# A multi-layer transformer with SwiGLU, several attention kinds, pooling and modulation

A Trainium2 kernel in Tile, and a series of changes to it. Each change is traced through the code, then its result is given.

The residual stream lives in eight `x` tiles, and each layer adds into them. `unit` loads a weight block by a sync-queue DMA into `raw`, and ScalarE and VectorE split it into `whi` and `wlo`, so that `mm3` sums three float32r matmuls per product in PSUM. Each layer opens its own PSUM and SBUF pools, which reuse the bytes of closed pools, and Tile makes a new tile wait until earlier tiles on its bytes are released by their last reader. During the `swiglu` layers, `tick` pops one entry of `extra` at a time: `load` fetches an `adaw` tile in the open phase's pool and `gather` reduces it, with `left` counting the ticks of the phase. After three `swiglu` layers `context` refills `extra` with the work of the second stream.

## The inputs

The reference program's inputs, by name, type and shape:

~~~text
x: float32 [1, 512, 1024]
ffn1_norm: float32 [2, 1024]
ffn1_w_gate: float32 [2, 1024, 2816]
ffn1_w_up: float32 [2, 1024, 2816]
ffn1_w_down: float32 [2, 2816, 1024]
ffn2_norm: float32 [2, 1024]
ffn2_w_gate: float32 [2, 1024, 2816]
ffn2_w_up: float32 [2, 1024, 2816]
ffn2_w_down: float32 [2, 2816, 1024]
mix_norm: float32 [2, 1024]
ev_w_in: float32 [1, 1024, 2840]
ev_w_out: float32 [1, 1024, 1024]
nsa_cmp_pos_k: float32 [1, 32, 64]
nsa_cmp_pos_v: float32 [1, 32, 64]
nsa_cmp_k_w1: float32 [1, 2048, 128]
nsa_cmp_k_w2: float32 [1, 128, 64]
nsa_cmp_v_w1: float32 [1, 2048, 128]
nsa_cmp_v_w2: float32 [1, 128, 64]
mla_w_in: float32 [1, 1024, 416]
mla_q_norm: float32 [1, 256]
mla_kv_norm: float32 [1, 128]
mla_w_uq: float32 [1, 256, 1536]
mla_w_ukv: float32 [1, 128, 2048]
mla_w_out: float32 [1, 1024, 1024]
final_norm: float32 [1024]
c_2: float32 [1, 1024]
ctx_2: float32 [1, 256, 1024]
c_ctx_2: float32 [1024]
ada_w_2: float32 [2, 1024, 6144]
ada_b_2: float32 [2, 6144]
norm_w_2: float32 [2, 2, 1024]
pool_w_2: float32 [1, 4, 256, 256]
pool_b_2: float32 [1, 1024]
pool_scale_2: float32 [1, 1024]
attn_w_qkv_2: float32 [1, 1024, 1536]
attn_q_gain_2: float32 [1, 128]
attn_k_gain_2: float32 [1, 128]
attn_w_o_2: float32 [1, 1024, 1024]
ret_w_in_2: float32 [0, 1024, 6144]
ret_decay_logit_2: float32 [0, 2, 4]
ret_gn_w_2: float32 [0, 2048]
ret_w_out_2: float32 [0, 2048, 1024]
ffn_w_up_2: float32 [2, 1024, 5632]
ffn_conv_w_2: float32 [2, 3, 5632]
ffn_conv_b_2: float32 [2, 5632]
ffn_w_down_2: float32 [2, 2816, 1024]
~~~

## The kernel

This version passes the check below. Parts that the changes do not touch are left out, as marked.

~~~python
import math
from contextlib import ExitStack, contextmanager
import numpy as np
import concourse.bacc as bacc
import concourse.bass as bass
import concourse.tile as tile
from concourse import mybir
from concourse.bass_utils import run_bass_kernel_spmd
F32 = mybir.dt.float32
F32R = mybir.dt.float32r
BF = mybir.dt.bfloat16
I32 = mybir.dt.int32
AF = mybir.ActivationFunctionType
OP = mybir.AluOpType
AX = mybir.AxisListType
PSUM = bass.MemoryType.PSUM
D, S, C, FF = 1024, 512, 256, 2816
KD = D // 128
KF = FF // 128
NB = S // 128
EPS = 1e-6
NEG = -1e30
PARTS = ((0, 8), (8, 16), (16, 22))
EV_GROUPS = (
# ... lines 25 to 31 left out
EV_W = tuple(sum(n for _, n in g) for g in EV_GROUPS)
def _rope_np(theta, pos, dims):
    inv = (np.float32(theta) ** (-np.arange(0, dims, 2, dtype=np.float32) / np.float32(dims))).astype(np.float32)
    ang = pos.astype(np.float32)[:, None] * inv[None, :]
    return np.cos(ang).astype(np.float32), np.sin(ang).astype(np.float32)
def _by_block(t):
    return np.ascontiguousarray(t.reshape(NB, 128, -1).transpose(1, 0, 2))
# ... lines 39 to 78 left out
def _cols(v):
    return np.asarray(v).reshape(-1, 128).T
COLS = {}
# ... lines 82 to 89 left out
def _ktiles(w):
    return w.reshape(w.shape[0] // 128, 128, w.shape[1])
def _up(wa, wb):
    k, n = wa.shape
    a = wa.reshape(KD, 128, n // 128, 128).transpose(2, 1, 0, 3)
    b = wb.reshape(KD, 128, n // 128, 128).transpose(2, 1, 0, 3)
    return np.ascontiguousarray(np.stack([a, b], 2)).reshape(n // 128, 128, 2048)
def _pairs(w, k0, k1):
    n = w.shape[1]
    t = w[k0 * 128:k1 * 128].reshape(k1 - k0, 128, n // 256, 2, 128).transpose(2, 1, 3, 0, 4)
    return np.ascontiguousarray(t).reshape(n // 256, 128, 2 * (k1 - k0) * 128)
def _down(w):
    out = np.zeros((12, 128, 2048), w.dtype)
    for i, (k0, k1) in enumerate(PARTS):
        out[4 * i:4 * i + 4, :, :2 * (k1 - k0) * 128] = _pairs(w, k0, k1)
    return out
# ... lines 106 to 114 left out
def pack(i):
# ... lines 116 to 157 left out
    pk, pv = (i[f"nsa_cmp_pos_{n}"][0].reshape(16, 2, 64).transpose(1, 2, 0).reshape(128, 16) for n in "kv")
    cols = [("f1", i["ffn1_norm"]), ("f2", i["ffn2_norm"]), ("mix", i["mix_norm"]), ("fin", i["final_norm"]),
            ("nw", i["norm_w_2"]), ("pb", i["pool_b_2"]), ("psc", i["pool_scale_2"]), ("ab", i["ada_b_2"]),
            ("mq", i["mla_q_norm"]), ("mkv", i["mla_kv_norm"]),
# ... lines 162 to 166 left out
class Net:
    def __init__(self, tc, aps, ctx):
        self.tc, self.nc, self.a, self.ctx = tc, tc.nc, aps, ctx
        nc = self.nc
        self.cst = ctx.enter_context(tc.tile_pool(name="cst", bufs=1))
        self.wp = ctx.enter_context(tc.tile_pool(name="wp", bufs=1))
        self.act = ctx.enter_context(tc.tile_pool(name="act", bufs=1))
        self.extra, self.left = [], 0
        self.cols = self.cst.tile([128, aps["cols"].shape[1]], F32, name="cols")
        nc.scalar.dma_start(self.cols, aps["cols"])
        self.x = [self.cst.tile([128, S], F32, name=f"x{k}") for k in range(KD)]
        self.raw0 = self.wp.tile([128, 2048], F32, name="raw", tag="raw", bufs=2)
        for k in range(KD):
            nc.sync.dma_start(self.x[k], aps["xT"][:, k])
            if k in (1, 7):
                at = 1024 * (k // 4)
                nc.sync.dma_start(self.raw0[:, at:at + 1024], aps["up"][0, 0, :, at:at + 1024])
        self.ident = self.cst.tile([128, 128], F32, name="ident")
        nc.sync.dma_start(self.ident, aps["ident"])
        causal = self.act.tile([128, 128], F32, name="causal", tag="dg", bufs=2)
        nc.sync.dma_start(causal, aps["causal"])
        self.identr = self.cst.tile([128, 128], F32R, name="identr")
        self.identb = self.cst.tile([128, 128], BF, name="identb")
        self.maskb = self.cst.tile([128, 128], BF, name="maskb")
        def tables():
            nc.vector.tensor_copy(self.identr, self.ident)
            nc.vector.tensor_copy(self.identb, self.ident)
            nc.vector.tensor_copy(self.maskb, causal)
        self.tables = tables
        self.ones = self.cst.tile([128, 128], F32, name="ones")
        nc.vector.memset(self.ones, 1.0)
        self.mean = self.cst.tile([128, 1], F32, name="mean")
        nc.vector.memset(self.mean, 1.0 / D)
    def col(self, name, i, n=1):
        at, w = COLS[name]
        assert i + n <= w
        return self.cols[:, at + i:at + i + n]
    @contextmanager
    def phase(self, name, **banks):
        with self.psum(name, **banks):
            with self.sbuf(name) as tp:
                yield tp
    @contextmanager
    def psum(self, name, **banks):
        with self.tc.tile_pool(name=name + "_ps", bufs=1, space=PSUM, reuse_waits="tile") as ps:
            self.ps, self.banks = ps, banks
            yield ps
    @contextmanager
    def sbuf(self, name):
        with self.tc.tile_pool(name=name + "_sb", bufs=1, reuse_waits="tile") as tp:
            self.tp = tp
            yield tp
    def bank(self, tag, name=None, dt=F32, n=512):
        return self.ps.tile([128, n], dt, name=name or tag, tag=tag, bufs=self.banks[tag])
    def tmp(self, tag, bufs, n=512, dt=F32, shape=None, name=None):
        return self.tp.tile(shape or [128, n], dt, name=name or tag, tag=tag, bufs=bufs)
    def raw(self, src, n=2048):
        t = self.wp.tile([128, 2048], F32, name="raw", tag="raw", bufs=2)
        self.nc.sync.dma_start(t[:, :n], src)
        return t
    def half(self, raw):
        nc = self.nc
        m = raw.shape[1]
        h = self.wp.tile([128, 1024], F32R, name="whi", tag="whi", bufs=3)
        l = self.wp.tile([128, 1024], F32R, name="wlo", tag="wlo", bufs=3)
        nc.scalar.copy(h[:, :m], raw)
        nc.vector.tensor_tensor(l[:, :m], raw, h[:, :m], op=OP.subtract)
        return h, l
    def unit(self, src, n=2048, chunk=1024):
        raw = self.raw(src, n)
        return [self.half(raw[:, at:min(at + chunk, n)]) for at in range(0, n, chunk)], chunk
    @staticmethod
    def blk(u, at, n=128):
        u, chunk = u
        h, l = u[at // chunk]
        at %= chunk
        assert at + n <= chunk
        return h[:, at:at + n], l[:, at:at + n]
    def mm3(self, ps, w, x, start, stop):
        mm = self.nc.tensor.matmul
        mm(ps, w[0], x[0], start=start, stop=False)
        mm(ps, w[0], x[1], start=False, stop=False)
        mm(ps, w[1], x[0], start=False, stop=stop)
    def split(self, h, l, src, scale=None):
        nc = self.nc
        if scale is None:
            nc.scalar.copy(h, src)
            nc.vector.tensor_tensor(l, src, h, op=OP.subtract)
        else:
            nc.scalar.activation(h, src, AF.Copy, scale=scale)
            nc.vector.scalar_tensor_tensor(l, src, scale, h, op0=OP.mult, op1=OP.subtract)
    def rsqrt(self, y, v, tmp):
        nc = self.nc
        nc.vector.tensor_scalar(tmp.bitcast(I32), v.bitcast(I32), 1, None, op0=OP.logical_shift_right)
        nc.vector.tensor_scalar(y.bitcast(I32), tmp.bitcast(I32), -1.0, float(0x5F3759DF), op0=OP.mult, op1=OP.add)
        for _ in range(3):
            nc.vector.tensor_tensor(tmp, y, y, op=OP.mult)
            nc.vector.scalar_tensor_tensor(tmp, tmp, -0.5, v, op0=OP.mult, op1=OP.mult)
            nc.vector.scalar_tensor_tensor(y, tmp, 1.5, y, op0=OP.add, op1=OP.mult)
    def pair(self, k):
        h = self.act.tile([128, S], F32R, name="xh", tag=f"xh{k}")
        l = self.act.tile([128, S], F32R, name="xl", tag=f"xl{k}")
        return h, l
    def squares(self, ss, k, src, scale=1.0):
        nc = self.nc
        if k == 0:
            nc.scalar.activation(ss, src, AF.Square, scale=scale)
        else:
            q = self.act.tile([128, S], F32, name="sq", tag="sq", bufs=2)
            n = src.shape[1]
            nc.scalar.activation(q[:, :n], src, AF.Square, scale=scale)
            nc.vector.tensor_tensor(ss, ss, q[:, :n], op=OP.add)
    def newss(self, n=S):
        t = self.act.tile([128, S], F32, name="ss", tag="ss", bufs=2)
        return t[:, :n]
    def scaled(self, g):
        xs, ss = [None] * KD, []
        def split(k):
            xs[k] = self.pair(k)
            self.split(*xs[k], self.x[k], g(k))
        def sq(k):
            if not ss:
                ss.append(self.newss())
            self.squares(ss[0], k, self.x[k])
        return (xs, ss), split, sq
    def meansq(self, ss, tag="ps", rows=D):
        nc = self.nc
        n = ss.shape[1] // 128
        ps = self.bank(tag, "pr")
        for b in range(n):
            nc.tensor.matmul(ps[:, b:b + 1], ss[:, b * 128:b * 128 + 128], self.mean, start=True, stop=True)
        v = self.act.tile([128, 16], F32, name="rv", tag="rv", bufs=4)
        return ps[:, 0:n], v, n
    def rnorm(self, ss, tag="ps"):
        nc = self.nc
        ps, v, n = self.meansq(ss, tag)
        nc.vector.tensor_scalar(v[:, 0:n], ps, EPS, None, op0=OP.add)
        self.rsqrt(v[:, 4:4 + n], v[:, 0:n], v[:, 8:8 + n])
        return v[:, 4:4 + n]
    def roots(self, ss, ss2):
        nc = self.nc
        r1 = self.rnorm(ss)
        ps, v, n = self.meansq(ss2)
        nc.vector.tensor_tensor(v[:, 0:n], ps, r1, op=OP.mult)
        nc.vector.tensor_tensor(v[:, 0:n], v[:, 0:n], r1, op=OP.mult)
        nc.vector.tensor_scalar(v[:, 0:n], v[:, 0:n], EPS, None, op0=OP.add)
        self.rsqrt(v[:, 4:4 + n], v[:, 0:n], v[:, 8:8 + n])
        nc.vector.tensor_tensor(v[:, 12:12 + n], v[:, 4:4 + n], r1, op=OP.mult)
        return r1, v[:, 12:12 + n]
    def spread(self, r, tag="ps", name="R"):
        nc = self.nc
        n = r.shape[1]
        ps = self.bank(tag, "pR")
        for b in range(n):
            dg = self.act.tile([128, 128], F32, name="dg", tag="dg", bufs=2)
            nc.vector.tensor_scalar(dg, self.ident, r[:, b:b + 1], None, op0=OP.mult)
            nc.tensor.matmul(ps[:, b * 128:b * 128 + 128], self.ones, dg, start=True, stop=True)
        R = self.tmp(name, 1)
        nc.scalar.copy(R[:, :n * 128], ps[:, :n * 128])
        return R[:, :n * 128]
    def swiglu(self, f, op, after, first=None):
        nc = self.nc
        xs, ss = op
        with self.phase(f"ffn{f}", ps=8):
            R = None
            wait = []
            self.left = KF + 6
            def evac(j, pg, pu):
                gt = self.tmp("gt", 3)
                nc.vector.tensor_tensor(gt, pg, R, op=OP.mult)
                nc.scalar.activation(gt, gt, AF.Silu)
                ut = self.tmp("ut", 3)
                nc.vector.tensor_tensor(ut, pu, R, op=OP.mult)
                nc.vector.tensor_tensor(ut, ut, gt, op=OP.mult)
                h = self.tmp("ah", 10, dt=F32R)
                l = self.tmp("al", 10, dt=F32R)
                self.split(h, l, ut)
                al.append((h, l))
            for i, (k0, k1) in enumerate(PARTS):
                al = []
                for j in range(k0, k1):
                    if j == 0 and first is not None:
                        u = first[0]
                    else:
                        u = self.unit(self.a["up"][f, j])
                    pg, pu = self.bank("ps", "pg"), self.bank("ps", "pu")
                    steps = [(p, o, k) for p, o in ((pg, 0), (pu, 1024)) for k in range(KD)]
                    if j == 0 and first is None:
                        steps.sort(key=lambda t: t[2])
                    for p, o, k in steps:
                        self.mm3(p, self.blk(u, o + k * 128), xs[k], k == 0, k == KD - 1)
                    if j == 0 and first is not None:
                        first[1]()
                    if j == 0:
                        r = self.rnorm(ss[0])
                        wait = [(j, pg, pu)]
                        self.tick()
                        continue
                    if j == 1:
                        R = self.spread(r)
                        evac(*wait[0])
                    evac(j, pg, pu)
                    if j < k1 - 1:
                        self.tick()
                n = k1 - k0
                for m2 in range(4):
                    u = self.unit(self.a["down"][f, 4 * i + m2, :, :2 * n * 128], 2 * n * 128)
                    pd = [self.bank("ps", "pd") for _ in range(2)]
                    steps = [(mm, k) for mm in range(2) for k in range(n)]
                    if m2 == 0:
                        steps.sort(key=lambda t: t[1] >= n - 2)
                    for mm, k in steps:
                        self.mm3(pd[mm], self.blk(u, (mm * n + k) * 128), al[k], k == 0, k == n - 1)
                    for mm, ps in enumerate(pd):
                        m = 2 * m2 + mm
                        nc.vector.scalar_tensor_tensor(self.x[m], ps, 0.5, self.x[m], op0=OP.mult, op1=OP.add)
                        if i == 2:
                            for fn in after:
                                fn(m)
                    if i < 2 or m2 == 0:
                        self.tick()
            self.totals()
    def tick(self):
        self.left -= 1
        if self.extra:
            for fn in self.extra.pop(0)[1:]:
                fn()
        if self.extra and self.left and self.extra[0][0] is not None:
            self.extra[0][0]()
    def residual(self, src, moving, after, late, gate=None):
        nc = self.nc
        for m2 in range(4):
            u = self.unit(src[m2])
            for mm in range(2):
                m = 2 * m2 + mm
                ps = self.bank("s", "pd")
                for k in range(KD):
                    self.mm3(ps, self.blk(u, (mm * KD + k) * 128), moving[k], k == 0, k == KD - 1)
                g = 1.0 if gate is None else gate(m)
                nc.vector.scalar_tensor_tensor(self.x[m], ps, g, self.x[m], op0=OP.mult, op1=OP.add)
                for fn in after:
                    fn(m)
        for fn in late:
            for m in range(KD):
                fn(m)
    def rope(self, view, half, tab):
        nc = self.nc
        h = view.shape[1]
        w = 2 * half
        t = self.tmp("ropet", 2, shape=[128, h, w], name="rt")
        u = self.tmp("ropeu", 2, shape=[128, h, w], name="ru")
        def tb(a, b):
            return tab[:, None, a:b].to_broadcast([128, h, b - a])
        nc.vector.tensor_tensor(t, view, tb(0, w), op=OP.mult)
        nc.vector.tensor_tensor(u[:, :, 0:half], view[:, :, half:w], tb(w, w + half), op=OP.mult)
        nc.vector.tensor_tensor(u[:, :, half:w], view[:, :, 0:half], tb(w + half, 2 * w), op=OP.mult)
        nc.vector.tensor_tensor(view, t, u, op=OP.add)
    def project(self, units, n, xs, evac, nb=NB, tag="s"):
        ps = {}
        for half in range(2):
# ... lines 427 to 486 left out
    def store(self, p):
        def done(bank):
            self.o[p] = self.pair(p)
            self.split(*self.o[p], bank)
        return done
    def dup_transpose(self, src, n, dst, b):
        nc = self.nc
        for c0 in range(0, n, 4):
# ... lines 495 to 501 left out
    def even(self, op, after, late):
# ... lines 503 to 505 left out
        SC = 0.125
        self.o = [None] * KD
        with self.phase("ev", s=4, t=2, o=2) as keep:
            rp = keep.tile([128, NB, 32], F32, name="rp")
            nc.scalar.dma_start(rp, a["ropep"])
            cneg = keep.tile([128, NB, 32], F32, name="cneg")
            nc.scalar.dma_start(cneg, a["cmpneg"])
            cone = keep.tile([128, NB, 32], F32, name="cone")
            nc.scalar.dma_start(cone, a["cmpone"])
            gates = keep.tile([128, NB, 24], F32, name="gates")
            VN = [keep.tile([128, 256], F32, name=f"vn{b}") for b in range(NB)]
            tq, tk, tv = [[keep.tile([128, 512], F32, name=f"t{n}{b}") for b in range(NB)] for n in "qkv"]
            kcT = keep.tile([128, 2, 32], F32, name="kcT")
            VB = keep.tile([128, 2, 2, 128], F32, name="VB")
            nc.vector.memset(VB, 0.0)
            QT = [keep.tile([128, 2, S], F32R, name="QT", tag="QT", bufs=4) for _ in range(4)]
            KT = [keep.tile([128, 2, 2, S], F32R, name="KT", tag="KT", bufs=2) for _ in range(2)]
# ... lines 523 to 525 left out
                def scale_into(dst, ps, b, n=512):
                    nc.scalar.activation(dst, ps[:, :n], AF.Copy, scale=r[:, b:b + 1])
# ... lines 528 to 535 left out
                def ev1(b, ps):
                    g1[b] = self.tmp("g1", 4)
                    scale_into(g1[b], ps, b)
                    v = g1[b].rearrange("p (h d) -> p h d", d=64)
                    self.rope(v[:, :, 0:16], 8, rp[:, b])
                def ev2(b, ps):
                    scale_into(VN[b], ps, b, 256)
                    nc.scalar.activation(gates[:, b], ps[:, 256:280], AF.Copy, scale=r[:, b:b + 1])
                def ev3(b, ps):
                    scale_into(tq[b], ps, b)
                    self.rope(tq[b].rearrange("p (h d) -> p h d", d=64)[:, :, 0:16], 8, rp[:, b])
                def ev4(b, ps):
                    scale_into(tk[b], ps, b)
                    self.rope(tk[b].rearrange("p (h d) -> p h d", d=64)[:, :, 0:16], 8, rp[:, b])
                def ev5(b, ps):
                    scale_into(tv[b], ps, b)
                def units(g):
                    n = EV_W[g]
                    return [a["evin"][2 * g + i, :, :4 * n] for i in range(2)]
# ... lines 555 to 635 left out
            with self.sbuf("ev_b") as tp:
                dl = self.act.tile([128, 512], F32, name="dl", tag="sq", bufs=2)
                nc.scalar.dma_start(dl, a["dil"])
                dmask = [tp.tile([128, 640], F32R, name=f"dm{i}") for i in range(2)]
# ... lines 640 to 678 left out
                def causal_qk(q, kh, kl):
                    def qk(s, i, n):
                        qb = q[:, i * 128:i * 128 + 128]
                        nc.tensor.matmul(s[:, :n], qb, kh[:, :n], start=True, stop=False)
                        nc.tensor.matmul(s[:, :n], qb, kl[:, :n], start=False, stop=False)
                        nc.tensor.matmul(s[:, i * 128:i * 128 + 128], self.identb, self.maskb, start=False, stop=True)
                    return qk
# ... lines 686 to 697 left out
                    def done(bank, p=p, g=g):
                        nc.tensor.matmul(bank, VB[:, g, p % 2], PTc[g], start=False, stop=True)
                        self.store(p)(bank)
# ... lines 701 to 709 left out
                def prep(p):
                    qt = keep.tile([128, 2, S], F32R, name="QT", tag="QT", bufs=4)
                    kt = keep.tile([128, 2, 2, S], F32R, name="KT", tag="KT", bufs=2)
# ... lines 713 to 738 left out
    def mla(self, op, after, late):
# ... lines 740 to 744 left out
        with self.phase("ml", s=4, t=2, o=2) as keep:
            rm = keep.tile([128, NB, 64], F32, name="rm")
            nc.scalar.dma_start(rm, a["ropem"])
            kr = keep.tile([128, NB, 2, 32], F32R, name="kr")
            cT = [[keep.tile([128, S], F32R, name=f"cT{c}{hl}") for hl in range(2)] for c in range(3)]
# ... lines 750 to 779 left out
                def at(c, b):
                    return tuple(x[:, b * 128:b * 128 + 128] for x in cT[c])
# ... lines 782 to 821 left out
                    def fn(s, i, n):
                        big = job[p]
                        qb = slice(i * 128, i * 128 + 128)
                        mm = nc.tensor.matmul
                        mm(s[:, :n], big[:, 0, 0, hh, qb], big[:, 1, 0, hh, :n], start=True, stop=False)
                        mm(s[:, :n], big[:, 0, 1, hh, qb], big[:, 1, 0, hh, :n], start=False, stop=False)
                        mm(s[:, :n], big[:, 0, 0, hh, qb], big[:, 1, 1, hh, :n], start=False, stop=False)
                        mm(s[:, qb], self.identb, self.maskb, start=False, stop=True)
# ... lines 830 to 843 left out
            self.residual(a["mlaout"], self.o, after, late)
    def silu_small(self, dst, src):
        nc = self.nc
        nc.scalar.activation(dst, src, AF.Silu)
    def ada_setup(self, pool):
        nc = self.nc
        self.sc = [self.cst.tile([128, KD], F32, name=f"silu{i}") for i in range(2)]
        for i, n in enumerate(("c", "cc")):
            nc.scalar.activation(self.sc[i], self.col(n, 0, KD), AF.Silu)
        self.mod = [self.cst.tile([128, 48], F32, name=f"mod{i}") for i in range(4)]
        parts = {}
        sel = self.cst.tile([128, 32], F32, name="sel")
        nc.scalar.dma_start(sel, self.a["sel"])
        raws = {}
        def load(l, j):
            raws[l, j] = self.tmp("adaw", 1, 2048)
            nc.sync.dma_start(raws[l, j], self.a["adaw"][l, j])
        def gather(l, j, c):
            if (l, j) not in raws:
                load(l, j)
            raw = raws[l, j]
            acc = self.tmp("adaacc", 2, 256)
            for k in range(KD):
                w = raw[:, 256 * k:256 * k + 256]
                s = self.sc[c][:, k:k + 1]
                if k == 0:
                    nc.vector.tensor_scalar(acc, w, s, None, op0=OP.mult)
                else:
                    nc.vector.scalar_tensor_tensor(acc, w, s, acc, op0=OP.mult, op1=OP.add)
            t = self.tmp("adat", 1, 256)
            nc.vector.transpose(t, acc)
            if (l, c) not in parts:
                parts[l, c] = [self.tmp("adapart", 4, 192), j, j]
            p = parts[l, c]
            p[2] = j + 1
            nc.vector.reduce_sum(p[0][:, 8 * j:8 * j + 8], t.rearrange("p (b j) -> p b j", j=32), axis=AX.X)
        def totals():
            for (l, c), (p, j0, j1) in parts.items():
                ps = self.bank("ps", "pa")
                r = p.rearrange("p (c q) -> p q c", q=4)
                lo, hi = 2 * j0, 2 * j1
                for q in range(4):
                    nc.tensor.matmul(ps[32 * q:32 * q + 32, lo:hi], sel, r[:, q, lo:hi], start=True, stop=True,
                                     tile_position=(0, 32 * q))
                nc.vector.tensor_tensor(self.mod[2 * l + c][:, lo:hi], ps[:, lo:hi],
                                        self.col("ab", 48 * l + lo, hi - lo), op=OP.add)
            parts.clear()
        self.totals = totals
        for l in range(2):
            for j in range(24):
                self.extra.append((lambda l=l, j=j: load(l, j), lambda l=l, j=j: gather(l, j, 0)))
                if l == 0 or j < 8:
                    self.extra.append((None, lambda l=l, j=j: gather(l, j, 1)))
    def mods(self, i, j):
        return lambda k: self.mod[i][:, 8 * j + k:8 * j + k + 1]
    def gain(self, name, l, j, i, extra=None):
        nc = self.nc
        t = self.cst.tile([128, KD], F32, name=name)
        nc.vector.scalar_tensor_tensor(t, self.mod[i][:, 8 * j:8 * j + 8], 1.0, self.col("nw", l * KD, KD),
                                       op0=OP.add, op1=OP.mult)
        if extra is not None:
            nc.vector.tensor_tensor(t, t, extra, op=OP.mult)
        return lambda k: t[:, k:k + 1]
# ... lines 907 to 914 left out
    def cpair(self, k):
        return [self.cp.tile([128, C], F32R, name=f"c{n}", tag=f"c{n}{k}") for n in "hl"]
    def pool_operand(self, k, x, R, A, sh, dst):
# ... lines 918 to 936 left out
        self.split(dst[0], dst[1], s[:, :n])
    def pool_out(self, ops, n, sg, bsg, resid, after):
        nc = self.nc
        u = self.unit(self.a["poolw"])
# ... lines 941 to 949 left out
    def pool_gains(self, name, i):
        nc = self.nc
        t = self.cst.tile([128, 2, KD], F32, name=name)
        nc.vector.tensor_tensor(t[:, 0], self.mod[i][:, 16:24], self.col("psc", 0, KD), op=OP.mult)
        nc.vector.tensor_tensor(t[:, 1], t[:, 0], self.col("pb", 0, KD), op=OP.mult)
        return (lambda m: t[:, 0, m:m + 1]), (lambda m: t[:, 1, m:m + 1])
    def ssq(self, src):
        ss = []
        def sq(k):
            if not ss:
                n = src[k].shape[1]
                ss.append(self.newss() if n == S else self.cp.tile([128, n], F32, name="css", tag="css", bufs=2))
            self.squares(ss[0], k, src[k])
        return ss, sq
    def conv_ffn(self, l, streams, after):
        nc = self.nc
        with self.phase(f"cf{l}", ps=8):
            W = sum(st["n"] for st in streams)
# ... lines 968 to 1013 left out
    def context(self):
        nc = self.nc
        a = self.a
        self.cps = ExitStack()
        self.cp = cp = self.cps.enter_context(
            self.tc.tile_pool(name="second", bufs=1, reuse_waits="tile", side="right"))
        self.ctx_tiles = ctx = [cp.tile([128, C], F32, name=f"ctx{k}") for k in range(KD)]
        self.edge = cp.tile([128, 64], F32, name="edge")
        self.hc = hc = [None] * KD
        box = {}
        def load():
            for k in range(KD):
                nc.sync.dma_start(ctx[k], a["ctxT"][:, k])
            nc.sync.dma_start(self.edge, a["edge"])
            box["g1"] = self.gain("cg1", 0, 1, 1)
            box["g2"] = self.gain("cg2", 1, 4, 1)
            box["sg"] = self.pool_gains("csg", 1)
        def stats():
            cs, sq = self.ssq(ctx)
            for k in range(KD):
                sq(k)
            box["ss"] = cs[0]
        def root():
            box["r"] = self.rnorm(box["ss"])
        def wide():
            box["R"] = self.spread(box["r"], name="Rc")
            box["ops"] = []
        def operand(k):
            box["ops"].append(self.cpair(k))
            self.pool_operand(k, ctx[k], box["R"], box["g1"](k), self.mods(1, 0)(k), box["ops"][k])
        def mix():
            self.pool_out(box["ops"], C, *box["sg"], ctx, ())
        def mod(k):
            hc[k] = self.cpair(k)
            self.modulate(hc[k], ctx[k], box["R"], box["g2"](k), self.mods(1, 3)(k))
        def shift():
            w = self.raw(a["poolw"])
            ps = [self.bank("ps", "psh") for _ in range(2)]
            for g in range(4):
                for k in range(2):
                    nc.tensor.matmul(ps[g // 2][0:1, 256 * (g % 2):256 * (g % 2) + 256], self.mods(0, 0)(2 * g + k),
                                     w[:, (2 * g + k) * 256:(2 * g + k) * 256 + 256], start=k == 0, stop=k == 1)
            row = self.tmp("shrow", 1, 1024)
            for i in range(2):
                nc.scalar.copy(row[0:1, 512 * i:512 * i + 512], ps[i][0:1])
            box["row"] = row
        def shift2():
            self.shw = cp.tile([128, 1024], F32, name="shw")
            for i in range(2):
                ps = self.bank("ps", "psb")
                nc.tensor.matmul(ps, self.ones[0:1, :], box["row"][0:1, 512 * i:512 * i + 512], start=True, stop=True)
                nc.scalar.copy(self.shw[:, 512 * i:512 * i + 512], ps)
        self.extra = [(None, load), (None, stats), (None, root), (None, wide)]
        self.extra += [(None, lambda k=k: operand(k)) for k in range(KD)]
        self.extra += [(None, mix), (None, stats), (None, root), (None, wide)]
        self.extra += [(None, lambda k=k: mod(k), lambda k=k: mod(k + 1)) for k in range(0, KD, 2)]
        self.extra += [(None, shift), (None, shift2)]
    def second(self, op, fin):
        nc = self.nc
        a = self.a
        assert not self.extra
        if True:
            xa, ss1 = op
            ctx, hc = self.ctx_tiles, self.hc
            gf = self.col("fin", 0, KD)
            cg3 = self.gain("cg3", 2, 1, 3)
            x2 = self.gain("xg2", 1, 4, 0)
# ... lines 1081 to 1083 left out
            with self.phase("pool", ps=8) as tp:
                band = tp.tile([128, 12, 144], F32, name="band")
                nc.scalar.dma_start(band, a["band"].rearrange("p (v n) -> p v n", v=12))
                u = self.unit(a["poolw"])
                zt = [tp.tile([128, 1024], F32, name=f"z{b}") for b in range(NB)]
                r1 = None
                for half in range(2):
                    zp = [self.bank("ps", "pz") for _ in range(NB)]
                    for g in (2 * half, 2 * half + 1):
                        for b in range(NB):
                            for k in range(2):
                                x = tuple(t[:, b * 128:b * 128 + 128] for t in xa[2 * g + k])
                                self.mm3(zp[b][:, 256 * (g % 2):256 * (g % 2) + 256], x,
                                         self.blk(u, (2 * g + k) * 256, 256), k == 0, k == 1)
                    if half == 0:
                        for b in range(NB):
                            nc.scalar.copy(zt[b][:, 0:512], zp[b])
                r1, v = self.roots(ss1[0], fin[0])
                for half, z in ((0, zt), (1, zp)):
                    for b in range(NB):
                        nc.vector.scalar_tensor_tensor(zt[b][:, 512 * half:512 * half + 512], z[b][:, 0:512], v[:, b:b + 1],
                                                       self.shw[:, 512 * half:512 * half + 512],
                                                       op0=OP.mult, op1=OP.add)
                R1 = self.spread(r1, name="Rb")
                xs_, sq = self.ssq(self.x)
                y = []
                for m in range(KD):
                    t = self.tmp("xr", 2)
                    nc.vector.tensor_tensor(t, self.x[m], R1, op=OP.mult)
                    nc.scalar.activation(self.x[m], t, AF.Identity, bias=bsg(m), scale=gf[:, m:m + 1])
                    ps = self.bank("ps", "pp")
                    parts = [(b, 128 * b, 128 * b + 128) for b in range(NB)]
                    parts += [(b, 128 * b + 128, 128 * b + 136) for b in range(NB - 1)]
                    parts += [(b, 128 * b - 8, 128 * b) for b in range(1, NB)]
                    for i, (b, lo, hi) in enumerate(parts):
                        vr, o = 3 * (m // 2) + (0, 1, 1, 2)[b], max(0, 128 * b - 8)
                        nc.tensor.matmul(ps[:, lo:hi], zt[b][:, 128 * m:128 * m + 128], band[:, vr, lo - o:hi - o],
                                         start=i == 0, stop=i == len(parts) - 1)
                    nc.vector.scalar_tensor_tensor(self.x[m], ps, sg(m), self.x[m], op0=OP.mult, op1=OP.add)
                    sq(m)
                R = self.spread(self.rnorm(xs_[0]))
                hx = []
                for k in range(KD):
                    hx.append(self.pair(k))
                    self.modulate(hx[k], self.x[k], R, x2(k), self.mods(0, 3)(k))
            if self.stop == 7:
                return self.cps.close()
            cs, csq = self.ssq(ctx)
            xs_, xsq = self.ssq(self.x)
            self.conv_ffn(0, [dict(n=C, xs=hc, res=ctx, gate=self.mods(1, 5), after=(csq,)),
                              dict(n=S, xs=hx, res=self.x, gate=self.mods(0, 5), after=(xsq,))], ())
            if self.stop == 8:
                return self.cps.close()
            with self.phase("an", ps=8):
                R = self.spread(self.rnorm(cs[0]))
                hc = []
                for k in range(KD):
                    hc.append(self.cpair(k))
                    self.modulate(hc[k], ctx[k], R, cg3(k), self.mods(3, 0)(k))
                R = self.spread(self.rnorm(xs_[0]))
                hx = []
                for k in range(KD):
                    hx.append(self.pair(k))
                    self.modulate(hx[k], self.x[k], R, x3(k), self.mods(2, 0)(k))
            xs_, sq = self.ssq(self.x)
# ... lines 1149 to 1151 left out
            with self.phase("fn", ps=8):
                R = self.spread(self.rnorm(xs_[0]))
                hx = []
                for k in range(KD):
                    hx.append(self.pair(k))
                    self.modulate(hx[k], self.x[k], R, x4(k), self.mods(2, 3)(k))
            def out(m):
                nc.sync.dma_start(a["out_0_dram"][:, m], self.x[m])
            self.conv_ffn(1, [dict(n=S, xs=hx, res=self.x, gate=self.mods(2, 5), after=(out,))], ())
    def axial(self, view, tab):
# ... lines 1162 to 1189 left out
    def attend(self, hx, hc, after):
# ... lines 1191 to 1194 left out
        NK = S + C
        with self.sbuf("at") as keep, ExitStack() as self.ctx2:
            ra = keep.tile([128, NB, 256], F32, name="ra")
            nc.scalar.dma_start(ra, a["ropea"])
            gn = keep.tile([128, 256], F32, name="gn")
            nc.scalar.dma_start(gn, a["gains"].to_broadcast([128, 256]))
            KT = [keep.tile([128, 2, NK], F32R, name=f"KTa{i}") for i in range(2)]
            VT = [[keep.tile([128, 256], F32R, name=f"va{b}{i}") for i in range(2)] for b in range(6)]
# ... lines 1203 to 1211 left out
            with self.psum("ata", s=6, t=2):
                def evkv(b, ps):
                    kt[b] = keep.tile([128, 256], F32, name=f"kt{b}")
                    nc.scalar.copy(kt[b], ps[:, 0:256])
                    self.split(VT[b][0], VT[b][1], ps[:, 256:512])
# ... lines 1217 to 1230 left out
                qpool = self.ctx2.enter_context(self.tc.tile_pool(name="atq", bufs=1, reuse_waits="tile"))
                QT = [[qpool.tile([128, 4, S], F32R, name=f"QTa{g}{i}") for i in range(2)] for g in range(2)]
                with self.sbuf("ata"):
                    def postkv():
                        self.head_norm([kt[b] for b in range(6)], 2, gn[:, 128:256])
                        for b in range(6):
                            if b < NB:
                                self.axial(kt[b].rearrange("p (h d) -> p h d", h=2), ra[:, b])
                            turn(kt[b], 2, KT, 128 * b)
                    qt = {}
                    def evq(g):
                        def fn(b, ps):
                            qt[g, b] = self.tmp("qt", 5)
                            nc.scalar.copy(qt[g, b], ps)
                        return fn
                    def postq(g):
                        self.head_norm([qt[g, b] for b in range(NB)], 4, gn[:, 0:128])
                        for b in range(NB):
                            self.axial(qt[g, b].rearrange("p (h d) -> p h d", h=4), ra[:, b])
                            turn(qt[g, b], 4, QT[g], 128 * b)
# ... lines 1251 to 1255 left out
            with self.psum("atb", s=2, t=2, o=2), self.sbuf("atb") as tp:
# ... lines 1257 to 1271 left out
                def turnp(u):
# ... lines 1273 to 1276 left out
                    for lo, hi in ((0, 4), (4, 6)):
                        t = self.bank("t", "pt")
                        for j in range(lo, hi):
                            nc.tensor.transpose(t[:, (j - lo) * 128:(j - lo) * 128 + 128],
                                                u["p"][:, j * 128:j * 128 + 128], self.ident)
                        c = (i % 2) * 128
                        d = [z[:, lo:hi, c:c + 128] for z in self.pt]
                        self.split(d[0], d[1], t[:, :(hi - lo) * 128].rearrange("p (j t) -> p j t", j=hi - lo))
                def values(u):
                    h, i = u["h"], u["i"]
# ... lines 1287 to 1290 left out
                    for j in range(6):
                        v = tuple(z[:, 128 * g:128 * g + 128] for z in VT[j])
                        self.mm3(ob, v, tuple(z[:, j] for z in u["pt"]), j == 0, j == 5)
                    if i == 3:
                        self.store(h)(self.obank)
                units = [dict(h=h, i=i) for h in range(8) for i in range(NB)]
                n = len(units)
                for k in range(n + 3):
                    if k < n:
# ... lines 1300 to 1302 left out
                    v = k - 3
                    if 0 <= v < n and v % 2 == 1:
                        values(units[v])
            with self.psum("atc", s=8):
                self.residual(a["awo"], self.o, after, (), gate=self.mods(2, 2))
def emit(tc, aps, stop=None):
    with ExitStack() as ctx:
        net = Net(tc, aps, ctx)
        net.stop = stop
        nc = tc.nc
        def norm(name, l):
            return lambda k: net.col(name, l * KD + k)
        op, f, q = net.scaled(norm("f1", 0))
        halves = []
        for k in range(KD):
            f(k)
            if k in (1, 7):
                halves.append(net.half(net.raw0[:, 1024 * (k // 4):1024 * (k // 4) + 1024]))
        def rest():
            for k in range(KD):
                q(k)
            net.tables()
            net.ada_setup(None)
        def steps(op):
            nxt, f, q = net.scaled(norm("mix", 0))
            yield net.swiglu(0, op, (f, q), ((halves, 1024), rest))
            op = nxt
            nxt, f, q = net.scaled(norm("f2", 0))
            yield net.even(op, (q,), (f,))
            op = nxt
            nxt, f, q = net.scaled(norm("f1", 1))
            yield net.swiglu(1, op, (f, q))
            op = nxt
            nxt, f, q = net.scaled(norm("mix", 1))
            yield net.swiglu(2, op, (f, q))
            op = nxt
            nxt, f, q = net.scaled(norm("f2", 1))
            yield net.mla(op, (q,), (f,))
            op = nxt
            net.context()
            gx = net.gain("xg1", 0, 1, 0, net.col("fin", 0, KD))
            nxt, f, q = net.scaled(gx)
            s2 = []
            def q2(k):
                if not s2:
                    s2.append(net.newss())
                net.squares(s2[0], k, net.x[k], net.col("fin", k))
            yield net.swiglu(3, op, (f, q, q2))
            yield net.second(nxt, s2)
        for i, _ in enumerate(steps(op)):
            if stop is not None and i + 1 >= min(stop, 7):
                break
        if stop is not None:
            for k in range(KD):
                nc.sync.dma_start(aps["out_0_dram"][:, k], net.x[k])
def kernel(**inputs):
    arrays = pack(inputs)
    nc = bacc.Bacc("TRN2", target_bir_lowering=False, num_devices=1)
    aps = {}
    for name, v in arrays.items():
        aps[name] = nc.dram_tensor(name, v.shape, mybir.dt.from_np(v.dtype), kind="ExternalInput").ap()
    aps["out_0_dram"] = nc.dram_tensor("out_0_dram", (128, KD, S), F32, kind="ExternalOutput").ap()
    with tile.TileContext(nc) as tc:
        emit(tc, aps)
    r = run_bass_kernel_spmd(nc, [arrays], core_ids=[0])
    y = np.asarray(r.results[0]["out_0_dram"])
    return np.ascontiguousarray(y.transpose(2, 1, 0)).reshape(1, S, D)
~~~

## The check

Each version is built for the chip and then run in the instruction-level simulator with its race detector on. The run must end, and the outputs must be finite and agree with the reference within bounds. A version can fail by a data race (a PSUM bank conflict among them), a semaphore race, a deadlock, NaN or inf, wrong values, a read of memory that it has not written, or a refusal by the build. The simulator fills memory that was never written with NaN and refuses most reads of bytes that still belong to an earlier tile. Tile gives a tile its slot at its first write; tiles of one tag take their slots in the order in which the code first writes them, while other ready work may be reordered; a deadlock over slots is found when the kernel is built.

## Change 1, to the kernel above

~~~diff
--- before.py
+++ after.py
@@ -172,27 +172,23 @@
         self.wp = ctx.enter_context(tc.tile_pool(name="wp", bufs=1))
         self.act = ctx.enter_context(tc.tile_pool(name="act", bufs=1))
         self.extra, self.left = [], 0
+        self.x = []
+        for k in range(KD):
+            t = self.cst.tile([128, S], F32, name=f"x{k}")
+            nc.sync.dma_start(t, aps["xT"][:, k])
+            self.x.append(t)
         self.cols = self.cst.tile([128, aps["cols"].shape[1]], F32, name="cols")
         nc.scalar.dma_start(self.cols, aps["cols"])
-        self.x = [self.cst.tile([128, S], F32, name=f"x{k}") for k in range(KD)]
-        self.raw0 = self.wp.tile([128, 2048], F32, name="raw", tag="raw", bufs=2)
-        for k in range(KD):
-            nc.sync.dma_start(self.x[k], aps["xT"][:, k])
-            if k in (1, 7):
-                at = 1024 * (k // 4)
-                nc.sync.dma_start(self.raw0[:, at:at + 1024], aps["up"][0, 0, :, at:at + 1024])
         self.ident = self.cst.tile([128, 128], F32, name="ident")
-        nc.sync.dma_start(self.ident, aps["ident"])
+        nc.scalar.dma_start(self.ident, aps["ident"])
+        self.identr = self.cst.tile([128, 128], F32R, name="identr")
+        nc.vector.tensor_copy(self.identr, self.ident)
+        self.identb = self.cst.tile([128, 128], BF, name="identb")
+        nc.vector.tensor_copy(self.identb, self.ident)
         causal = self.act.tile([128, 128], F32, name="causal", tag="dg", bufs=2)
-        nc.sync.dma_start(causal, aps["causal"])
-        self.identr = self.cst.tile([128, 128], F32R, name="identr")
-        self.identb = self.cst.tile([128, 128], BF, name="identb")
+        nc.scalar.dma_start(causal, aps["causal"])
         self.maskb = self.cst.tile([128, 128], BF, name="maskb")
-        def tables():
-            nc.vector.tensor_copy(self.identr, self.ident)
-            nc.vector.tensor_copy(self.identb, self.ident)
-            nc.vector.tensor_copy(self.maskb, causal)
-        self.tables = tables
+        nc.vector.tensor_copy(self.maskb, causal)
         self.ones = self.cst.tile([128, 128], F32, name="ones")
         nc.vector.memset(self.ones, 1.0)
         self.mean = self.cst.tile([128, 1], F32, name="mean")
@@ -224,17 +220,18 @@
         t = self.wp.tile([128, 2048], F32, name="raw", tag="raw", bufs=2)
         self.nc.sync.dma_start(t[:, :n], src)
         return t
-    def half(self, raw):
-        nc = self.nc
-        m = raw.shape[1]
-        h = self.wp.tile([128, 1024], F32R, name="whi", tag="whi", bufs=3)
-        l = self.wp.tile([128, 1024], F32R, name="wlo", tag="wlo", bufs=3)
-        nc.scalar.copy(h[:, :m], raw)
-        nc.vector.tensor_tensor(l[:, :m], raw, h[:, :m], op=OP.subtract)
-        return h, l
     def unit(self, src, n=2048, chunk=1024):
+        nc = self.nc
         raw = self.raw(src, n)
-        return [self.half(raw[:, at:min(at + chunk, n)]) for at in range(0, n, chunk)], chunk
+        out = []
+        for at in range(0, n, chunk):
+            m = min(chunk, n - at)
+            h = self.wp.tile([128, 1024], F32R, name="whi", tag="whi", bufs=3)
+            l = self.wp.tile([128, 1024], F32R, name="wlo", tag="wlo", bufs=3)
+            nc.scalar.copy(h[:, :m], raw[:, at:at + m])
+            nc.vector.tensor_tensor(l[:, :m], raw[:, at:at + m], h[:, :m], op=OP.subtract)
+            out.append((h, l))
+        return out, chunk
     @staticmethod
     def blk(u, at, n=128):
         u, chunk = u
@@ -324,13 +321,13 @@
         R = self.tmp(name, 1)
         nc.scalar.copy(R[:, :n * 128], ps[:, :n * 128])
         return R[:, :n * 128]
-    def swiglu(self, f, op, after, first=None):
+    def swiglu(self, f, op, after):
         nc = self.nc
         xs, ss = op
         with self.phase(f"ffn{f}", ps=8):
             R = None
             wait = []
-            self.left = KF + 6
+            self.left = KF + 5
             def evac(j, pg, pu):
                 gt = self.tmp("gt", 3)
                 nc.vector.tensor_tensor(gt, pg, R, op=OP.mult)
@@ -345,18 +342,13 @@
             for i, (k0, k1) in enumerate(PARTS):
                 al = []
                 for j in range(k0, k1):
-                    if j == 0 and first is not None:
-                        u = first[0]
-                    else:
-                        u = self.unit(self.a["up"][f, j])
+                    u = self.unit(self.a["up"][f, j])
                     pg, pu = self.bank("ps", "pg"), self.bank("ps", "pu")
                     steps = [(p, o, k) for p, o in ((pg, 0), (pu, 1024)) for k in range(KD)]
-                    if j == 0 and first is None:
+                    if j == 0:
                         steps.sort(key=lambda t: t[2])
                     for p, o, k in steps:
                         self.mm3(p, self.blk(u, o + k * 128), xs[k], k == 0, k == KD - 1)
-                    if j == 0 and first is not None:
-                        first[1]()
                     if j == 0:
                         r = self.rnorm(ss[0])
                         wait = [(j, pg, pu)]
@@ -383,7 +375,7 @@
                         if i == 2:
                             for fn in after:
                                 fn(m)
-                    if i < 2 or m2 == 0:
+                    if i < 2:
                         self.tick()
             self.totals()
     def tick(self):
@@ -1313,19 +1305,13 @@
         def norm(name, l):
             return lambda k: net.col(name, l * KD + k)
         op, f, q = net.scaled(norm("f1", 0))
-        halves = []
         for k in range(KD):
             f(k)
-            if k in (1, 7):
-                halves.append(net.half(net.raw0[:, 1024 * (k // 4):1024 * (k // 4) + 1024]))
-        def rest():
-            for k in range(KD):
-                q(k)
-            net.tables()
-            net.ada_setup(None)
+            q(k)
+        net.ada_setup(None)
         def steps(op):
             nxt, f, q = net.scaled(norm("mix", 0))
-            yield net.swiglu(0, op, (f, q), ((halves, 1024), rest))
+            yield net.swiglu(0, op, (f, q))
             op = nxt
             nxt, f, q = net.scaled(norm("f2", 0))
             yield net.even(op, (q,), (f,))
~~~

The change loads `x` first, runs the squares, table copies and `ada_setup` before the first `swiglu`, drops the preloaded weight unit, and ticks only in the first two `down` parts with `left` at `KF + 5`. Two things are to be checked: whether `maskb` is filled from `causal` before its `dg` slot is reused, and whether every `raws` tile that `gather` reads belongs to the phase then open.

`causal` fills one of the two `dg` slots, and `nc.vector.tensor_copy(self.maskb, causal)` reads it inside `__init__`. `spread` first writes its `dg` tiles later in the code, and the slot is released only after that copy, so `maskb` is right.

A phase ticks 7 + 7 + 5 times in its up units and 8 times in its `down` parts: 27, equal to `left`, so the last tick loads nothing. For `l == 0`, `extra` holds two entries per `j`. The first phase pops indices 0 to 26 and ends on `gather(0, 13, 0)`. Index 27, `gather(0, 13, 1)`, runs in `swiglu(1)` and reads `raws[0, 13]` from the closed `ffn0_sb`.

That `adaw` tile stays held across `even`, whose tiles on the same bytes wait for it. The late `gather` first writes `adaacc` of `ffn1_sb`, on bytes that `even` must give up first. The evacuations of `even` stop, its four `s` banks stay full, the matmuls behind them keep the three `whi` slots, and the copies waiting for `whi` keep both `raw` slots.

Verdict: it deadlocks.

Result: the version deadlocked.

~~~text
DeadlockException: Deadlock detected!
Tile pj_3080 (needed by I-3081, InstMatmult from kernel.py::244) is waiting for a slot of tag 's' of pool 'ev_ps' (bufs=4); all of that tag's slots are held by pj_2910, pj_2923, pj_2936, pj_2949.
Tile whi_3138 (needed by I-3140, InstTensorCopy from kernel.py::231) is waiting for a slot of tag 'whi' (without tag= or offset=, a tile's tag is its name) of pool 'wp' (bufs=3); all of that tag's slots are held by whi_3072, whi_3076, whi_3134.
Tile raw_3284 (needed by I-3285, InstDMACopy from kernel.py::221) is waiting for a slot of tag 'raw' (without tag= or offset=, a tile's tag is its name) of pool 'wp' (bufs=2); all of that tag's slots are held by raw_3132, raw_3222.
If the tiles on a line above must be live at the same time, raise bufs= for their tag or give some of them another tag.
[cut]
~~~

## Change 2, to the kernel above

~~~diff
--- before.py
+++ after.py
@@ -172,27 +172,23 @@
         self.wp = ctx.enter_context(tc.tile_pool(name="wp", bufs=1))
         self.act = ctx.enter_context(tc.tile_pool(name="act", bufs=1))
         self.extra, self.left = [], 0
+        self.x = []
+        for k in range(KD):
+            t = self.cst.tile([128, S], F32, name=f"x{k}")
+            nc.sync.dma_start(t, aps["xT"][:, k])
+            self.x.append(t)
         self.cols = self.cst.tile([128, aps["cols"].shape[1]], F32, name="cols")
         nc.scalar.dma_start(self.cols, aps["cols"])
-        self.x = [self.cst.tile([128, S], F32, name=f"x{k}") for k in range(KD)]
-        self.raw0 = self.wp.tile([128, 2048], F32, name="raw", tag="raw", bufs=2)
-        for k in range(KD):
-            nc.sync.dma_start(self.x[k], aps["xT"][:, k])
-            if k in (1, 7):
-                at = 1024 * (k // 4)
-                nc.sync.dma_start(self.raw0[:, at:at + 1024], aps["up"][0, 0, :, at:at + 1024])
         self.ident = self.cst.tile([128, 128], F32, name="ident")
-        nc.sync.dma_start(self.ident, aps["ident"])
+        nc.scalar.dma_start(self.ident, aps["ident"])
+        self.identr = self.cst.tile([128, 128], F32R, name="identr")
+        nc.vector.tensor_copy(self.identr, self.ident)
+        self.identb = self.cst.tile([128, 128], BF, name="identb")
+        nc.vector.tensor_copy(self.identb, self.ident)
         causal = self.act.tile([128, 128], F32, name="causal", tag="dg", bufs=2)
-        nc.sync.dma_start(causal, aps["causal"])
-        self.identr = self.cst.tile([128, 128], F32R, name="identr")
-        self.identb = self.cst.tile([128, 128], BF, name="identb")
+        nc.scalar.dma_start(causal, aps["causal"])
         self.maskb = self.cst.tile([128, 128], BF, name="maskb")
-        def tables():
-            nc.vector.tensor_copy(self.identr, self.ident)
-            nc.vector.tensor_copy(self.identb, self.ident)
-            nc.vector.tensor_copy(self.maskb, causal)
-        self.tables = tables
+        nc.vector.tensor_copy(self.maskb, causal)
         self.ones = self.cst.tile([128, 128], F32, name="ones")
         nc.vector.memset(self.ones, 1.0)
         self.mean = self.cst.tile([128, 1], F32, name="mean")
@@ -224,17 +220,18 @@
         t = self.wp.tile([128, 2048], F32, name="raw", tag="raw", bufs=2)
         self.nc.sync.dma_start(t[:, :n], src)
         return t
-    def half(self, raw):
-        nc = self.nc
-        m = raw.shape[1]
-        h = self.wp.tile([128, 1024], F32R, name="whi", tag="whi", bufs=3)
-        l = self.wp.tile([128, 1024], F32R, name="wlo", tag="wlo", bufs=3)
-        nc.scalar.copy(h[:, :m], raw)
-        nc.vector.tensor_tensor(l[:, :m], raw, h[:, :m], op=OP.subtract)
-        return h, l
     def unit(self, src, n=2048, chunk=1024):
+        nc = self.nc
         raw = self.raw(src, n)
-        return [self.half(raw[:, at:min(at + chunk, n)]) for at in range(0, n, chunk)], chunk
+        out = []
+        for at in range(0, n, chunk):
+            m = min(chunk, n - at)
+            h = self.wp.tile([128, 1024], F32R, name="whi", tag="whi", bufs=3)
+            l = self.wp.tile([128, 1024], F32R, name="wlo", tag="wlo", bufs=3)
+            nc.scalar.copy(h[:, :m], raw[:, at:at + m])
+            nc.vector.tensor_tensor(l[:, :m], raw[:, at:at + m], h[:, :m], op=OP.subtract)
+            out.append((h, l))
+        return out, chunk
     @staticmethod
     def blk(u, at, n=128):
         u, chunk = u
@@ -324,7 +321,7 @@
         R = self.tmp(name, 1)
         nc.scalar.copy(R[:, :n * 128], ps[:, :n * 128])
         return R[:, :n * 128]
-    def swiglu(self, f, op, after, first=None):
+    def swiglu(self, f, op, after):
         nc = self.nc
         xs, ss = op
         with self.phase(f"ffn{f}", ps=8):
@@ -345,18 +342,12 @@
             for i, (k0, k1) in enumerate(PARTS):
                 al = []
                 for j in range(k0, k1):
-                    if j == 0 and first is not None:
-                        u = first[0]
-                    else:
-                        u = self.unit(self.a["up"][f, j])
+                    u = self.unit(self.a["up"][f, j])
                     pg, pu = self.bank("ps", "pg"), self.bank("ps", "pu")
-                    steps = [(p, o, k) for p, o in ((pg, 0), (pu, 1024)) for k in range(KD)]
-                    if j == 0 and first is None:
-                        steps.sort(key=lambda t: t[2])
-                    for p, o, k in steps:
-                        self.mm3(p, self.blk(u, o + k * 128), xs[k], k == 0, k == KD - 1)
-                    if j == 0 and first is not None:
-                        first[1]()
+                    for k in range(KD):
+                        self.mm3(pg, self.blk(u, k * 128), xs[k], k == 0, k == KD - 1)
+                    for k in range(KD):
+                        self.mm3(pu, self.blk(u, 1024 + k * 128), xs[k], k == 0, k == KD - 1)
                     if j == 0:
                         r = self.rnorm(ss[0])
                         wait = [(j, pg, pu)]
@@ -1313,19 +1304,13 @@
         def norm(name, l):
             return lambda k: net.col(name, l * KD + k)
         op, f, q = net.scaled(norm("f1", 0))
-        halves = []
         for k in range(KD):
             f(k)
-            if k in (1, 7):
-                halves.append(net.half(net.raw0[:, 1024 * (k // 4):1024 * (k // 4) + 1024]))
-        def rest():
-            for k in range(KD):
-                q(k)
-            net.tables()
-            net.ada_setup(None)
+            q(k)
+        net.ada_setup(None)
         def steps(op):
             nxt, f, q = net.scaled(norm("mix", 0))
-            yield net.swiglu(0, op, (f, q), ((halves, 1024), rest))
+            yield net.swiglu(0, op, (f, q))
             op = nxt
             nxt, f, q = net.scaled(norm("f2", 0))
             yield net.even(op, (q,), (f,))
~~~

The change loads `x` first, moves the table copies, squares and `ada_setup` ahead of the first `swiglu`, drops the preloaded weight unit, and always finishes `pg` before `pu`. Two things are to be checked: whether the ticks in each `swiglu` still match `left`, so that no `adaw` tile is read after its phase, and whether `causal` is read into `maskb` before `spread` reuses `dg`.

`left` is still `KF + 6`, which is 28. The up units tick 7 + 7 + 5 times, since the last unit of each part does not tick, and `if i < 2 or m2 == 0` adds 4 + 4 + 1: 28. On the last tick `left` is 0, so no `load` runs ahead of the next phase. `extra` holds 48 entries for `l == 0` and 32 for `l == 1`, and its first 64 are pairs that start at even indices. The phases end after indices 27 and 55, both between pairs, and three phases give 84 ticks for 80 entries. Every `gather` therefore reads an `adaw` tile of its own phase, and the tiles that `ada_setup` itself makes are all `cst` tiles.

`causal` takes one of two `dg` slots, and its copy into `maskb` stands in `__init__`, ahead of every `spread`. The copy needs only the DMA of `causal`, so the slot is released without waiting for another `dg`. `pg` and `pu` are separate banks, each opened at `k == 0`, so their order alters no sum.

Verdict: it passes the check.

Result: the version passed the check.

## Change 3, on top of change 2

~~~diff
--- before.py
+++ after.py
@@ -344,21 +344,20 @@
                 for j in range(k0, k1):
                     u = self.unit(self.a["up"][f, j])
                     pg, pu = self.bank("ps", "pg"), self.bank("ps", "pu")
-                    for k in range(KD):
-                        self.mm3(pg, self.blk(u, k * 128), xs[k], k == 0, k == KD - 1)
-                    for k in range(KD):
-                        self.mm3(pu, self.blk(u, 1024 + k * 128), xs[k], k == 0, k == KD - 1)
+                    steps = [(p, o, k) for p, o in ((pg, 0), (pu, 1024)) for k in range(KD)]
+                    if j == 0:
+                        steps.sort(key=lambda t: t[2])
+                    for p, o, k in steps:
+                        self.mm3(p, self.blk(u, o + k * 128), xs[k], k == 0, k == KD - 1)
                     if j == 0:
                         r = self.rnorm(ss[0])
                         wait = [(j, pg, pu)]
-                        self.tick()
                         continue
                     if j == 1:
                         R = self.spread(r)
                         evac(*wait[0])
                     evac(j, pg, pu)
-                    if j < k1 - 1:
-                        self.tick()
+                    self.tick()
                 n = k1 - k0
                 for m2 in range(4):
                     u = self.unit(self.a["down"][f, 4 * i + m2, :, :2 * n * 128], 2 * n * 128)
~~~

The change interleaves the `pg` and `pu` matmuls of the first unit by `k`, removes the tick after that unit, and ticks after every later up unit. Two things are to be checked: whether `pg` and `pu` each keep their own accumulation group under the interleaved order, and whether `left` stops `load` at the last tick of a phase, so that `adaw` is read only in the phase that wrote it.

`pg` and `pu` are two `ps` tiles of 512 fp32 columns, one bank each. The Trainium skill's page "PSUM — Partial Sum Buffer" states that a first matmul clears written bits only in its own bank. Sorting by `k` keeps `k == 0` first for both, so both sums hold.

Up units 1 to 21 tick 21 times and `down` ticks 9 times: 30, against a `left` of 28. `left` is 0 at tick 28 and -2 at tick 30, and `if self.extra and self.left` takes -2 as true. Tick 30 pops index 29. Index 30 starts a pair, so `load(0, 15)` writes an `adaw` tile of `ffn0_sb` on that phase's last tick, and `gather(0, 15, 0)` reads it in `swiglu(1)`.

Tiles of `even` on those bytes wait for that read. The read's result goes to `adaacc` of `ffn1_sb`, on bytes that `even` still has to use. So `even` cannot empty its four `s` banks, the stalled matmuls hold all three `whi` slots, and the unsplit weights hold both `raw` slots.

Verdict: it deadlocks.

Result: the version deadlocked.

~~~text
DeadlockException: Deadlock detected!
Tile pj_3120 (needed by I-3121, InstMatmult from kernel.py::244) is waiting for a slot of tag 's' of pool 'ev_ps' (bufs=4); all of that tag's slots are held by pj_2950, pj_2963, pj_2976, pj_2989.
Tile whi_3178 (needed by I-3180, InstTensorCopy from kernel.py::231) is waiting for a slot of tag 'whi' (without tag= or offset=, a tile's tag is its name) of pool 'wp' (bufs=3); all of that tag's slots are held by whi_3112, whi_3116, whi_3174.
Tile raw_3324 (needed by I-3325, InstDMACopy from kernel.py::221) is waiting for a slot of tag 'raw' (without tag= or offset=, a tile's tag is its name) of pool 'wp' (bufs=2); all of that tag's slots are held by raw_3172, raw_3262.
If the tiles on a line above must be live at the same time, raise bufs= for their tag or give some of them another tag.
[cut]
~~~

## Change 4, on top of change 2

~~~diff
--- before.py
+++ after.py
@@ -327,7 +327,7 @@
         with self.phase(f"ffn{f}", ps=8):
             R = None
             wait = []
-            self.left = KF + 6
+            self.left = KF + 8
             def evac(j, pg, pu):
                 gt = self.tmp("gt", 3)
                 nc.vector.tensor_tensor(gt, pg, R, op=OP.mult)
@@ -357,24 +357,20 @@
                         R = self.spread(r)
                         evac(*wait[0])
                     evac(j, pg, pu)
-                    if j < k1 - 1:
-                        self.tick()
+                    self.tick()
                 n = k1 - k0
                 for m2 in range(4):
                     u = self.unit(self.a["down"][f, 4 * i + m2, :, :2 * n * 128], 2 * n * 128)
-                    pd = [self.bank("ps", "pd") for _ in range(2)]
-                    steps = [(mm, k) for mm in range(2) for k in range(n)]
-                    if m2 == 0:
-                        steps.sort(key=lambda t: t[1] >= n - 2)
-                    for mm, k in steps:
-                        self.mm3(pd[mm], self.blk(u, (mm * n + k) * 128), al[k], k == 0, k == n - 1)
-                    for mm, ps in enumerate(pd):
+                    for mm in range(2):
                         m = 2 * m2 + mm
+                        ps = self.bank("ps", "pd")
+                        for k in range(n):
+                            self.mm3(ps, self.blk(u, (mm * n + k) * 128), al[k], k == 0, k == n - 1)
                         nc.vector.scalar_tensor_tensor(self.x[m], ps, 0.5, self.x[m], op0=OP.mult, op1=OP.add)
                         if i == 2:
                             for fn in after:
                                 fn(m)
-                    if i < 2 or m2 == 0:
+                    if i < 2:
                         self.tick()
             self.totals()
     def tick(self):
@@ -1325,6 +1321,7 @@
             yield net.mla(op, (q,), (f,))
             op = nxt
             net.context()
+            net.every = 1
             gx = net.gain("xg1", 0, 1, 0, net.col("fin", 0, KD))
             nxt, f, q = net.scaled(gx)
             s2 = []
~~~

The change ticks after every up unit and only in the first two `down` parts, sets `left` to `KF + 8`, takes `pd` banks one at a time, and sets `net.every`. Two things are to be checked: whether the ticks of a phase equal `left` and end it between `gather` calls that share a `raws` tile, and whether each `al` pair stays live until its last `down` matmul.

All 22 up units tick, and `if i < 2` gives 8 more: 30, equal to `KF + 8`. On the thirtieth tick `left` is 0, so no `load` runs. The first 64 of the 80 entries in `extra` are pairs on one `raws` tile, starting at even indices. The first two phases end after indices 29 and 59, between pairs, and the third pops the last 20. Both `gather` calls and their `load` share a phase. `context` queues 22 entries for the 30 ticks of `swiglu(3)`, so `second` finds the list empty. No printed line reads `net.every`.

`ah` and `al` have 10 slots each, and a part fills at most 8. Every `m2` reads all `n` pairs twice, once per `mm`, so a pair is released after the matmuls of `m2` = 3. The next part writes two pairs into spare slots and waits from the third. The matmuls it waits for stand earlier in the code and need only written pairs, weights and one of 8 banks, so the wait ends.

Verdict: it passes the check.

Result: the version passed the check.

## Change 5, on top of change 4

~~~diff
--- before.py
+++ after.py
@@ -351,7 +351,6 @@
                     if j == 0:
                         r = self.rnorm(ss[0])
                         wait = [(j, pg, pu)]
-                        self.tick()
                         continue
                     if j == 1:
                         R = self.spread(r)
@@ -1321,7 +1320,6 @@
             yield net.mla(op, (q,), (f,))
             op = nxt
             net.context()
-            net.every = 1
             gx = net.gain("xg1", 0, 1, 0, net.col("fin", 0, KD))
             nxt, f, q = net.scaled(gx)
             s2 = []
~~~

The change removes the tick after the first up unit of each `swiglu` and deletes the assignment to `net.every`. Two things are to be checked: whether the remaining ticks still empty `extra` before `context` replaces it and before `second` asserts it empty, and whether both `gather` calls on one `raws` tile, and the `load` before them, fall in the same phase.

Each tick pops one entry. A phase now has 21 up ticks and 8 `down` ticks, 29 in all. Three phases give 87 ticks for 80 entries, and the 22 entries of `context` fit in the fourth, so `extra` is empty where it must be.

The first phase pops indices 0 to 28. Index 28 is `gather(0, 14, 0)`, while its partner, index 29, `gather(0, 14, 1)`, runs in `swiglu(1)` and reads `raws[0, 14]` of the closed `ffn0_sb`. A second fault is that `left` ends at 1, so at the end of `swiglu(1)` `load(1, 5)` runs early. The first is met first, because `even` stands between `swiglu(0)` and `swiglu(1)`.

The `adaw` tile is held across `even`, and tiles of `even` on its bytes wait. The late `gather` needs `adaacc` of `ffn1_sb`, on bytes that `even` has to use and release first. The evacuations stop with four `s` banks full, the waiting matmuls hold three `whi` slots, and the waiting splits hold both `raw` slots.

Verdict: it deadlocks.

Result: the version deadlocked.

~~~text
DeadlockException: Deadlock detected!
Tile pj_3106 (needed by I-3107, InstMatmult from kernel.py::244) is waiting for a slot of tag 's' of pool 'ev_ps' (bufs=4); all of that tag's slots are held by pj_2936, pj_2949, pj_2962, pj_2975.
Tile whi_3164 (needed by I-3166, InstTensorCopy from kernel.py::231) is waiting for a slot of tag 'whi' (without tag= or offset=, a tile's tag is its name) of pool 'wp' (bufs=3); all of that tag's slots are held by whi_3098, whi_3102, whi_3160.
Tile raw_3310 (needed by I-3311, InstDMACopy from kernel.py::221) is waiting for a slot of tag 'raw' (without tag= or offset=, a tile's tag is its name) of pool 'wp' (bufs=2); all of that tag's slots are held by raw_3158, raw_3248.
If the tiles on a line above must be live at the same time, raise bufs= for their tag or give some of them another tag.
[cut]
~~~
